# A change to a kernel

A Trainium2 kernel in raw Bass. Each change is traced through the code before it is run; then its result is given, and at the end why.

## The inputs

From the reference program:

~~~python
D_MODEL = 1024
BATCH = 1
SEQ = 1024
DEPTH = 1
HEAD_A = 64
N_HEADS_A = 8
C_A = N_HEADS_A * HEAD_A
R_DECAY = 64
R_ICLR = 64
R_VRES = 32
GN_EPS = HEAD_A * 1e-5
C_B = 512
CONV_W = 3
C_C = 512
POOL_WINDOWS = (2, 4, 8, 16)
N_POOL_GROUPS = 4
G_C = C_C // N_POOL_GROUPS
N_BRANCH = 3
BRANCH_W = 512
NORM_EPS = 1e-6
N_RWKV_IN = 4 * C_A + R_DECAY + R_ICLR
N_CONV_IN = 4 * C_B
N_POOL_IN = 2 * C_C
N_GATE_IN = N_BRANCH * D_MODEL
N_IN = N_RWKV_IN + N_CONV_IN + N_POOL_IN + N_GATE_IN
N_META = 16
CHUNK = 64
META_PAD = (-N_META) % CHUNK
N_FGROUPS = 4
FGROUP_DIM = 128
F_WIDTH = N_FGROUPS * FGROUP_DIM
N_HEADS = 8
HEAD_DK = 128
HEAD_DV = 128
QK_WIDTH = N_HEADS * HEAD_DK
V_WIDTH = N_HEADS * HEAD_DV
QKV_WIDTH = 2 * QK_WIDTH + V_WIDTH
CONV_K = 5
SPLIT_SIZES = (F_WIDTH, QKV_WIDTH, V_WIDTH, 4 * N_HEADS, D_MODEL, D_MODEL)
IN_WIDTH = sum(SPLIT_SIZES)
N_GROUPS = 8
EXPERTS_PER_GROUP = 8
N_EXPERTS = N_GROUPS * EXPERTS_PER_GROUP
TOP_K = 2
D_EXPERT = 256
def setup_inputs(seed=0):
    out = dict(first_inputs(seed))
    for name, value in second_inputs(seed + 1).items():
        if name != "x":
            out[name + "_2"] = value
    return out
def setup_inputs(seed=0):
    import zlib
    import numpy as np
    out = dict(_drawn_inputs(seed))
    spreads = {}
    factors = {'rwkv_w_up': 8.0,
     'rwkv_a0': 3.107,
     'rwkv_gn_b': 4.422,
     'a_log_bwd_2': 2.744,
     'out_norm_g_2': 3.628,
     'b_router_group_2': 17.89,
     'b_router_expert_2': 23.167}
    for name, (base, spread) in spreads.items():
        noise = np.random.default_rng([zlib.crc32(name.encode()), seed]).standard_normal(out[name].shape)
        drawn = base * np.exp(spread * noise) if base else spread * noise
        out[name] = jnp.asarray(drawn.astype(out[name].dtype))
    for name, factor in factors.items():
        out[name] = (out[name] * factor).astype(out[name].dtype)
    return out
~~~

## The kernel

This version passes the check below. Parts that the changes do not touch are left out, as marked.

~~~python
from contextlib import ExitStack, nullcontext
import itertools
import numpy as np
import concourse.bass as bass
from concourse import mybir
F32 = mybir.dt.float32
I32 = mybir.dt.int32
F32R = mybir.dt.float32r
ALU = mybir.AluOpType
ACT = mybir.ActivationFunctionType
AX = mybir.AxisListType
ds = bass.ds
P = 128
D = 1024
KT = D // P
EPS = 1e-6
SEQ = 1024
N_META = 16
LEN = SEQ + N_META
# ... lines 20 to 33 left out
HEADS = 8
DK = 128
F_W = 512
QKV_AT = F_W
Z_AT = QKV_AT + 3 * HEADS * DK
AB_AT = Z_AT + HEADS * DK
GF_AT = AB_AT + 4 * HEADS
IN2 = GF_AT + 2 * D
ROWS = 104
NCH = LEN // ROWS
HD = 2 * HEADS
OUT_TILES = SEQ // P
# ... lines 46 to 48 left out
N_GRP = 8
N_EXP = 64
# ... lines 51 to 63 left out
N_CHO = 4
# ... lines 65 to 86 left out
    def wait_turn(self, eng, turn):
        eng.wait_ge(self.sem, turn * self.n + 1)
# ... lines 89 to 92 left out
    def wait(self, eng, turn, *key):
        eng.wait_ge(self.sem, turn * self.n + self.value[key])
# ... lines 95 to 104 left out
class Stage:
# ... lines 106 to 114 left out
    def sb(self, name, shape, dt=F32):
        return self.ctx.enter_context(self.nc.sbuf_tensor(f"{self.name}_{name}_sb", shape, dt))
    def ps(self, name, shape, dt=F32):
        return self.ctx.enter_context(self.nc.psum_tensor(f"{self.name}_{name}_ps", shape, dt))
# ... lines 119 to 125 left out
        st = Stage(nc, ctx, name)
# ... lines 127 to 152 left out
class Stretch:
# ... lines 154 to 176 left out
    def column_of(self, i, u, width):
        column, turn = self.tiles[u % self.per]
        return ds(i * turn + (column + (turn if u == self.per else 0)), width)
    def load(self, sp, i, u, width=P, column=None):
        s = self.place(u)
        sp.wait_ge(self.w_split, self.number(i, u) + 1)
        at = self.column_of(i, u, width) if column is None else slice(column, column + width)
# ... lines 184 to 211 left out
    def split_in_parts(self, dve, i, u):
        s = self.place(u)
        w, hi, lo = self.w_sb[:, s, :, :], self.w_hi[:, s, :, :], self.w_lo[:, s, :, :]
# ... lines 215 to 266 left out
class NormOpening:
    XS, AHEAD = 4, 3
    def __init__(self, nc, src, rows, n_tiles, gain, ident_d, rms_d):
        st = self.sems = Stage(nc, None, "norm_opening")
        self.src, self.rows = src, rows
        self.gain_d, self.ident_d, self.rms_d = gain, ident_d, rms_d
        at = NORM_AT
        def placed(name, shape):
            nonlocal at
            here, at = at, at + -(-4 * int(np.prod(shape)) // 32) * 32
            return nc.alloc_sbuf_tensor_at(f"norm_opening_{name}_sb", [P, *shape], F32, offset=here)
        self.x_in = placed("x_in", [self.XS, D])
        self.gain = placed("gain", [D])
        self.ident = placed("ident", [P])
        self.rms_cols = placed("rms_cols", [2])
# ... lines 282 to 315 left out
def norm_project(nc, name, src, n_tok, rows, gain, stream, stretches, ident_d, rms_d, beside=None, opening=None):
    n_tiles = n_tok // rows
    h_hi, h_lo = stream.h_hi, stream.h_lo
    with ExitStack() as ctx:
        st = Stage(nc, ctx, name)
# ... lines 321 to 323 left out
        if opening:
            st.adopt(opening)
            assert nc.sbuf_base <= NORM_AT and (opening.XS, opening.AHEAD) == (XS, AHEAD)
            st.sb("opening", [P, (NORM_END - nc.sbuf_base) // 4])
            junk = st.sb("junk", [P, 2, D])
            ident, rms_cols, gain_sb, x_in, xn = opening.ident, opening.rms_cols, opening.gain, opening.x_in, opening.xn
# ... lines 330 to 332 left out
        else:
            ident = st.sb("ident", [P, P])
            rms_cols = st.sb("rms_cols", [P, 2])
# ... lines 336 to 472 left out
        def _(pe):
# ... lines 474 to 500 left out
            def multiply(tiles, i, u, width, after, at):
                begun = len(early) if tiles is first and isinstance(i, int) and i == u == 0 else 0
# ... lines 503 to 506 left out
        st = Stage(nc, ctx, "conv")
# ... lines 508 to 586 left out
        st = Stage(nc, ctx, "pool")
# ... lines 588 to 684 left out
def rwkv_prepare(nc, pT, prm, blockones_d, chunk_mask_d, ar_d, bk_d, v_d, wc_d, bonus_d, sz_d, tiles):
    columns, mu_lora, w_up, a_up = prm
    with ExitStack() as ctx:
        st = Stage(nc, ctx, "prep")
# ... lines 689 to 694 left out
        raw = st.sb("rkvz", [P, 4, 1 + N])
# ... lines 696 to 878 left out
        st = Stage(nc, ctx, "scan_opening")
# ... lines 880 to 892 left out
def rwkv_scan(nc, opening, wc_d, masks_d, yT_d, tiles):
    NP = CT
# ... lines 895 to 898 left out
    with ExitStack() as ctx:
        st = Stage(nc, ctx, "scan")
        masks = st.sb("masks", [P, 4, RC])
        assert SLOTS == opening.SLOTS and NP == CT
        ar, bk, vb = opening.ar, opening.bk, opening.v
        wc = st.sb("wc", [P, NP, RCH])
        S = st.sb("S", [P, 2, NP, RC])
        gb = st.sb("gb", [P, 2, NP, 2, RC])
# ... lines 907 to 915 left out
        U = st.sb("U", [P, NP, RC])
# ... lines 917 to 934 left out
        px = Plan(st.sem("pe_crossed"), [key for key in order if key != ("gv",)])
# ... lines 936 to 950 left out
        pr = Plan(st.sem("pe_recurred"), [("rhs",), ("U",), ("dS",), ("Y",)])
# ... lines 952 to 1223 left out
        def _(a):
# ... lines 1225 to 1228 left out
            def prepare(c, key):
                s = c % 2
                x, *w = key
                if x == "tok":
                    z, = w
                    if z == 0 and c >= 2:
                        pr.wait_turn(a, c - 1)
                        qr.wait_turn(a, c - 1)
                    (px if z else pe).wait(a, c, "v")
                    ac.step(a.activation(tok[:, s, pairs[z], :, :].rearrange("p a m t -> p m a t"),
                                         bank[:, A_B + z, 0:2 * HERE * RC].rearrange("p (m a t) -> p m a t", m=2, t=RC), ACT.Copy), *key)
                elif x == "v":
                    z, = w
                    (px if z else pe).wait(a, c, x)
# ... lines 1243 to 1254 left out
                else:
                    px.wait(a, c, *key)
# ... lines 1257 to 1263 left out
            for c in range(RCH):
# ... lines 1265 to 1270 left out
                pr.wait(a, c, "U")
                ar_.step(a.activation(U[:, :, :], region(R_B, 0, NP, RC), ACT.Copy), "U")
                upto("gv")
                pr.wait(a, c, "Y")
# ... lines 1275 to 1288 left out
        def _(g):
            go.begin(g)
            g.wait_ge(cst, 32)
            for c in range(RCH):
                for r in rounds:
                    dv.wait(g, c, "NT", r)
                    if r > 2:
                        px.wait(g, c, "P", r - 2)
                    elif r == 1 and c:
                        px.wait(g, c - 1, "P", ROUNDS)
                    go.step(g.tensor_tensor(nti[:, r % 2, :, :], nn[:, r % 2, pairs[1], 1, :],
                                            masks[:, EYE, :].unsqueeze(1).broadcast_to([P, HERE, RC]), ALU.add), "NT", r)
class MergeOpening:
    def __init__(self, nc, w):
        st = self.sems = Stage(nc, None, "merge")
        self.w = w.rearrange("(k p) d -> p k d", p=P)
        at = MERGE_AT
        def placed(name, shape, dt=F32):
            nonlocal at
            at += 4 * int(np.prod(shape))
            return nc.alloc_sbuf_tensor_at(f"merge_{name}_sb", [P, *shape], dt, offset=at - 4 * int(np.prod(shape)))
        self.y_hi = placed("y_hi", [CT, SEQ], F32R)
        self.y_lo = placed("y_lo", [CT, SEQ], F32R)
        self.wb = placed("wb", [2, CT, P])
# ... lines 1313 to 1320 left out
    def load(self, eng, yT):
        for k in range(CT):
            eng.dma_start(self.y_lo[:, k, :].bitcast(F32), yT[k * P:(k + 1) * P, :]).then_inc(self.y_ld[k], 16)
        for s in range(2):
            eng.dma_start(self.wb[:, s, :, :], self.w[:, :, s * P:(s + 1) * P]).then_inc(self.w_ld[s], 16)
def rwkv_finish(nc, yT_d, bonus_d, sz_d, gn_w, gn_b, blockmean_d, gn_eps_d, yaT, tiles, merge, ybT):
    with ExitStack() as ctx:
        st = Stage(nc, ctx, "fin")
# ... lines 1329 to 1445 left out
        def _(dve):
# ... lines 1447 to 1470 left out
            for j in range(CT):
                if j == 2:
                    for s in range(2):
                        dve.wait_ge(merge.w_ld[s], 16)
                        dve.tensor_copy(merge.wb_hi[:, s, :, :], merge.wb[:, s, :, :]).then_inc(merge.w_high, 1)
# ... lines 1476 to 1479 left out
def gate_merge_out(nc, name, n_tok, rows, branches, gates, w_out, post_gain, resid_in, resid_out, neghalf_d, copy=None, router=None,
                   experts=None, begun=None, ready_first=None, following=None):
# ... lines 1482 to 1485 left out
    kts = [w.shape[0] // P for w, _ in branches]
    with ExitStack() as ctx:
        st = Stage(nc, ctx, name)
        if ready_first:
            st.adopt(ready_first)
        KY = sum(kts)
        N0 = 1 if begun is not None else 0
        J0 = kts[0] if ready_first else sum(kts[:N0])
        RAW = 5 if router else 6
        if experts:
            y_hi, y_lo, raw = experts.y_hi, experts.y_lo, begun[1]
        else:
# ... lines 1498 to 1500 left out
            def placed(name, at, shape, dt=F32):
                return nc.alloc_sbuf_tensor_at(f"{name}_sb", [P, *shape], dt, offset=at)
            raw = placed("mix_raw", NORM_AT, [RAW, n_tok])
            gate = placed("mix_gate", NORM_AT + 4 * RAW * n_tok, [2, n_tok])
            stg_hi, stg_lo = (placed(f"mix_{n}", NORM_END + 4 * q * 2 * KT * rows, [2, KT, rows], F32R) for q, n in enumerate(("stg_hi", "stg_lo")))
            gain = placed("mix_gain", NORM_END + 16 * KT * rows, [D])
            assert NORM_END + 16 * KT * rows + 4 * D <= MERGE_AT
        if ready_first:
# ... lines 1509 to 1514 stand in the diff
        if experts:
            gate = st.sb("gate", [P, 2, n_tok])
        tmp = st.sb("tmp", [P, n_tok])
        acc = st.sb("acc", [P, n_tok]) if router else None
        mT = begun[0] if N0 else st.sb("mT", [P, KT, n_tok])
        neghalf = st.sb("neghalf", [P, 1])
# ... lines 1521 to 1524 left out
        if N0:
            wo_first_hi = st.sb("wo_first_hi", [P, J0, D], F32R)
            wo_first_lo = st.sb("wo_first_lo", [P, J0, D], F32R)
        elif ready_first:
# ... lines 1529 to 1539 left out
        if max(kts) == KT:
            stg_hi, stg_lo = wb_hi[:, :, :, 0:rows], wb_lo[:, :, :, 0:rows]
        if experts:
            res = st.sb("res", [P, 2, D])
        wo_raw = [raw[:, k, 0:D] for k in range(RAW)] + [res[:, s, :] for s in range(2)] + ([acc[:, 0:D]] if router else [])
        assert len(wo_raw) == KT
# ... lines 1546 to 1548 left out
        if router:
            assert post_gain is None and max(kts) == KT and n_tok >= D
            r_gain_d, w_rg, b_rg, w_re, b_re, ident_d, rms_d, hn_d, chosen, low_ids, low_ids_d = router
            ident = st.sb("ident", [P, P])
            rms_cols = st.sb("rms_cols", [P, 2])
# ... lines 1554 to 1631 left out
        wb_ld = st.sems("unit_weights_loaded")
# ... lines 1633 to 1640 left out
        merged = st.sem("merged_tile_ready")
# ... lines 1642 to 1659 left out
        def units(eng, step, first=True, opened=None, behind_first=None, spare=None, between=None):
            last = KT // 2 - 1
            for n in range(N0, NB):
# ... lines 1663 to 1665 left out
                lo, hi = int(n == N0), last - 1 if n else last
# ... lines 1667 to 1692 left out
        def _(sp):
            column = lambda i, s: ds(i * (2 * P) + s * P, P)
            def load_weights(n, i, s):
                sp.wait_ge(wb_split, number(n, i, s) + 1)
                sp.dma_start(wb[:, s, 0:kts[n], :],
                             branches[n][0].rearrange("(k p) d -> p k d", p=P)[:, :, column(i, s)]).then_inc(wb_ld[s], 16)
            def load_unit(unit, behind):
# ... lines 1700 to 1703 left out
                sp.dma_start(gate[:, s, :], gates[n][column(i, s), :]).then_inc(gate_ld[s], 16)
            def load_consts():
                if ready_first:
                    sp.wait_ge(ready_first.ya_stored, 16 * kts[-1])
# ... lines 1708 to 1714 left out
                        sp.dma_start(dst, src).then_inc(rt_ld, 16)
            for q in range(2 if N0 else 0):
                sp.sem_inc(wb_ld[q], N0 * KT // 2 * 16)
                sp.sem_inc(gate_ld[q], N0 * KT // 2 * 16)
            if ready_first:
# ... lines 1720 to 1725 stand in the diff
            if router:
                sp.wait_ge(merged, KT)
                wait_w_out(sp, KT)
                sp.dma_start(r_gain, row(r_gain_d)).then_inc(r_gain_ld, 16)
            for k in range(KT):
# ... lines 1731 to 1736 left out
            if experts:
                experts.load_consts(sp)
                sp.wait_ge(prod, n_units + 2)
                for e in range(2):
                    experts.load_gate_up(sp, e, e)
                    experts.load_down(sp, e, e)
# ... lines 1743 to 1752 left out
            if experts:
# ... lines 1754 to 1759 left out
        def _(pe):
            pe.sem_inc(prod, N0 * KT + 2)
# ... lines 1762 to 1839 left out
        def _(act):
            for q in stored:
                act.sem_inc(q, 16)
# ... lines 1843 to 1851 left out
            if N0:
                act.sem_inc(sig, N0 * KT)
                act.sem_inc(y_hi_rdy, J0)
                for j in range(J0 + RAW, KY):
                    load_y(j)
            elif ready_first:
                act.sem_inc(y_hi_rdy, J0)
                open_gate((0, 0, 0), None)
                act.wait_ge(ready_first.ya_stored, 16 * kts[-1])
# ... lines 1861 to 1908 left out
            def norm(i, s, take_before):
# ... lines 1910 to 1913 left out
                act.dma_start(hn_d[ds(i * (2 * rows) + s * rows, rows), :], hn[:rows, s, :]).then_inc(hn_st[s], 16)
# ... lines 1915 to 1951 left out
        def _(pool):
            if N0:
                pool.sem_inc(y_split_pool, low_by_pool(J0))
# ... lines 1955 to 1978 left out
            if router:
                pool.wait_ge(rt_ld, n_router)
                with pool.Fori(0, n_tiles // 2) as i:
                    for s in range(2):
                        pool.wait_ge(sq_rdy, 2 * i + s + 1)
                        pool.tensor_tensor(r_ms[:rows, s:s + 1], r_ssq[:rows, s:s + 1], rms_cols[:rows, 0:1], ALU.add).then_inc(r_ms_rdy, 1)
                        pool.wait_ge(r_ms_rdy, 2 * i + s + 1)
                        pool.tensor_tensor(r_rstd[:rows, s:s + 1], r_ms[:rows, s:s + 1], rms_cols[:rows, 1:2], ALU.pow).then_inc(r_rstd_rdy, 1)
        @block.vector
        def _(dve):
            dve.sem_inc(used, N0 * KT + 2)
            dve.sem_inc(o_rdy, 2)
            dve.sem_inc(staged, 2)
            units_ready = 2 if ready_first else N0 * KT
            dve.sem_inc(wb_split, units_ready + 2)
            if J0:
                dve.sem_inc(wb_hi_rdy, units_ready)
                dve.sem_inc(y_split, low_by_dve(J0))
# ... lines 1997 to 2195 left out
        st = Stage(nc, ctx, "qkv")
# ... lines 2197 to 2358 left out
def fourier_and_decays(p2T, tile_stored, chan_d, fold_d, yfT, alog_d, dtb_d, dirs_d, chunk_mask_d, gc_d, tot_d, etot_d, sc_d, meta_d):
    def beside(st, ident, bank, x_in, x_used, n_x):
        N, H, Q = LEN, LEN // 2, LEN // 4
# ... lines 2362 to 2431 left out
        def sync(sp):
# ... lines 2433 to 2446 left out
            def load_group(g):
# ... lines 2448 to 2450 left out
                sp.dma_start(f[:, :], p2T[g * P:(g + 1) * P, :]).then_inc(f_ld, 16)
# ... lines 2452 to 2469 left out
            sp.dma_start(meta_d, meta[:, :, :]).then_inc(stored, 16)
# ... lines 2471 to 2503 left out
        def scalar(s):
# ... lines 2505 to 2513 left out
            for use in uses[1:]:
# ... lines 2515 to 2538 left out
                elif k == CO:
                    yield window[use] + 1
                    s.wait_ge(y_rdy, 4 * g + 4)
                    s.dma_start(yfT[g * P:(g + 1) * P, :], yf[:, :]).then_inc(y_st, 16)
            yield END
            s.wait_ge(y_st, 16 * G)
        def vector(v):
# ... lines 2546 to 2563 left out
            def fold_group(g):
# ... lines 2565 to 2567 left out
                v.tensor_copy(plus[:, 0:H + 1:H], f[:, 0:H + 1:H]).then_inc(summed, 1)
                v.tensor_tensor(minus[:, 1:H], f[:, 1:H], f[:, N - 1:H:-1], ALU.subtract).then_inc(summed, 1)
# ... lines 2570 to 2578 left out
            def take_tokens(g, n):
# ... lines 2580 to 2585 left out
                if n == 0:
                    v.tensor_tensor(yf[:, 0:H + 1:2], sin[:, 0:Q + 1], cos[:, 0:Q + 1], ALU.add).then_inc(y_rdy, 1)
                    last = v.tensor_tensor(yf[:, N - 2:H:-2], cos[:, 1:Q], sin[:, 1:Q], ALU.subtract)
                else:
                    v.tensor_tensor(yf[:, 1:H:2], sin[:, 0:Q], cos[:, 0:Q], ALU.add).then_inc(y_rdy, 1)
# ... lines 2591 to 2614 left out
            assert c.n == 15
        return sync, tensor, scalar, vector
    return beside
class DeltaOpening:
    def __init__(self, nc, ctx, gc_d, etot_d, sc_d, dmask_d, strict_d, ident_d, eye_d, gout_d):
        st = Stage(nc, ctx, "dlt_opening")
        R, N = P, SEQ
        self.gc_d, self.etot_d, self.sc_d = gc_d, etot_d, sc_d
        self.ident = st.sb("ident", [P, P])
# ... lines 2624 to 2630 left out
        self.consts = ((self.dmask[:, :, :], dmask_d), (self.ident[:, :], ident_d), (self.strict[:, :], strict_d),
# ... lines 2632 to 2637 left out
        sp.dma_start(self.gcr[:, d, :], self.gc_d[hd:hd + 1, N_META:].broadcast_to([P, SEQ])).then_inc(self.gs_ld, 16)
        sp.dma_start(self.sc[:, h % 4, d, :, :].rearrange("t k c -> t (k c)"),
                     self.sc_d[hd:hd + 1, :, :].rearrange("a t k -> (a t) k")).then_inc(self.gs_ld, 16)
        sp.dma_start(self.et[:, h % 4, d, :], self.etot_d[hd:hd + 1, :].broadcast_to([P, DCH])).then_inc(self.gs_ld, 16)
    def load(self, sp):
        for dst, src in self.consts:
# ... lines 2644 to 2650 stand in the diff
    ROUNDS = 5
    part = (slice(0, CA), slice(CA, P))
    rows = (slice(0, CA), slice(CA, R))
    PLACES = 3 * NCH
    with ExitStack() as ctx:
        st = Stage(nc, ctx, "dlt")
        ident, dmask, strict, gout, eye = opening.ident, opening.dmask, opening.strict, opening.gout, opening.eye
# ... lines 2658 to 2662 left out
        behind_q = nc.sbuf_base
        vT = st.sb("vT", [P, N])
        MB_ROWS = 32
        NB_META = P // MB_ROWS
        MG = H // NB_META
# ... lines 2668 to 2672 left out
        km = st.sb("meta_kT", [P, H, MB_ROWS])
        vm = st.sb("meta_vT", [P, H, MB_ROWS])
        meta_mask = st.sb("meta_mask", [P, P])
        own_block = st.sb("own_block", [P, 2 * NB_META])
        if nc.sbuf_base < MERGED_AT:
            st.sb("room", [P, (MERGED_AT - nc.sbuf_base) // 4])
        behind_vtok = nc.sbuf_base
# ... lines 2680 to 2682 left out
        behind_qk = nc.sbuf_base
# ... lines 2684 to 2695 left out
        behind_p = nc.sbuf_base
        S = st.sb("S", [P, 2, 2, P])
        rh = st.sb("rh", [R, 2, P])
        U = st.sb("U", [R, 2, 2, P])
# ... lines 2700 to 2705 left out
        state0 = st.sb("state0", [P, H, P])
        fy_d, fw_d = first_branch
        FK = fw_d.shape[0] // P
        LIVE = SEQ
        pcs = pieces(LIVE)
# ... lines 2711 to 2725 stand in the diff
        gate = placed("unit_gate", w_at + 3 * 4 * 2 * FK * P, [3, LIVE])
        assert f_at + 3 * 4 * FK * LIVE <= behind_p - 4 * NCH * R * 2 and behind_vtok <= MERGED_AT and MERGED_AT + 4 * KT * LIVE <= behind_qk - 2 * 2 * 4 * NCH * R
        fy_ld = st.sems("first_branch_loaded", FK)
        fw_ld = st.sems("unit_weights_loaded")
        fg_ld = st.sems("unit_gate_loaded", 3)
# ... lines 2731 to 2738 left out
        next_ld = st.sem("next_branch_loaded")
        column = lambda u: slice(u * P, (u + 1) * P)
        def load_unit_weights(eng, u):
            eng.dma_start(fw_raw[:, u % 2, :, :], fw_d.rearrange("(k p) d -> p k d", p=P)[:, :, column(u)]).then_inc(fw_ld[u % 2], 16)
        def load_unit_gate(eng, u):
            eng.dma_start(gate[:, u % 3, :], first_gates[column(u), :]).then_inc(fg_ld[u % 3], 16)
# ... lines 2745 to 2770 left out
        TU = 2 * NCH // 4
        t_mats = lambda u: [(m // NCH, m % NCH) for m in range(4 * u, 4 * u + 4)]
        NG = len(GROUPS)
        hc = lambda g: range(g * NCH // 2, (g + 1) * NCH // 2)
        hs = lambda g: slice(g * NCH // 2, (g + 1) * NCH // 2)
        FILLS = [("kk", 0), ("qk", 0), ("kk", 1), ("qk", 1)]
# ... lines 2777 to 2794 left out
        pa = Plan(st.sem("pe_prepared"), [(x, g) for x in "vk" for g in range(NG)] + FILLS + [("T", u) for u in range(TU)])
# ... lines 2796 to 2804 left out
        pb = Plan(st.sem("pe_straight"), [x for x in pe_order if x[0] != "ym"])
        px = Plan(st.sem("pe_crossed"), [("n", z) for z in range(2)] + [x for x in pe_order if x[0] in ("NT", "P", "ym")])
        ab = Plan(st.sem("act_straight"), [("n", f) for f in range(NF)] + [("NT", *w) for w in powers] + [("pt", g) for g in halves])
        ax = Plan(st.sem("act_crossed"), [("NT", *w) for w in powers])
        vb = Plan(st.sem("dve_straight"), [("P", *w) for w in powers] + [("ym", g) for g in halves]
                  + [("w", g, d) for g in halves for d in dirs])
        vx = Plan(st.sem("dve_crossed"), [("pc", z) for z in range(2)] + [("P", *w) for w in powers])
        gb = Plan(st.sem("pool_inverted"), [("pc", 0)] + [("p", d, x) for d in dirs for x in halves])
# ... lines 2813 to 2815 left out
        pr = Plan(st.sem("pe_recurred"), [(x, k, d) for k in range(NCH) for x in ("KS", "U", "dS", "O") for d in dirs
# ... lines 2817 to 2890 left out
        def _(sp):
# ... lines 2892 to 2901 left out
            def load_v(h):
                if h:
                    pa.wait(sp, h - 1, "v", NG - 1)
                if h >= 3:
                    sp.wait_ge(gs_ld, 96 * h + 96)
                sp.dma_start(vT[:, :], vT_d[h * P:(h + 1) * P, N_META:]).then_inc(v_ld, 16)
            def load_k(h):
                if h >= 3:
                    pr.wait_turn(sp, h - 2)
                    sp.wait_ge(v_ld, 16 * h + 16)
                    sp.wait_ge(z_ld, 16 * (h - 3) + 16)
                sp.dma_start(kT[:, h % 3, :], kT_d[h * P:(h + 1) * P, N_META:]).then_inc(k_ld[h % 3], 16)
                if h >= 3:
                    sp.wait_ge(k_ld[h % 3], 32 * (h // 3) + 16)
                sp.dma_start(qT[:, h % 3, :], qT_d[h * P:(h + 1) * P, N_META:]).then_inc(k_ld[h % 3], 16)
            def load_z(h):
                if h:
                    sp.wait_ge(stored, 16 * h)
                sp.dma_start(zT[:, :], p2T[Z_AT + h * P:Z_AT + (h + 1) * P, N_META:]).then_inc(z_ld, 16)
            def store_y(h):
                vd.wait(sp, h, "y", NG - 1)
                sp.dma_start(ydT[h * P:(h + 1) * P, N_META:], zT[:, :]).then_inc(stored, 16)
# ... lines 2924 to 2928 left out
            load_k(2)
            load_z(0)
            load_decays(2)
            load_v(2)
            for h in range(H):
# ... lines 2934 to 2946 stand in the diff
                        load_unit_gate(sp, u)
                if h:
                    store_y(h - 1)
                    load_z(h)
                if h + 3 < H:
                    load_k(h + 3)
            pr.wait_turn(sp, H)
# ... lines 2954 to 2962 stand in the diff
                plan.begin(t)
            t.wait_ge(cst, opening.n_cst)
            def prepare(h):
                s = h % 3
                def bank_free(x, g):
# ... lines 2968 to 2974 left out
                    elif TASKS[i] in FILLS:
# ... lines 2976 to 2978 left out
                for x, src in (("v", vT[:, :]), ("k", kT[:, s, :])):
                    for g in range(NG):
# ... lines 2981 to 2984 left out
                        elif (x, g) == ("k", 0):
                            t.wait_ge(k_ld[s], 32 * (h // 3) + 32)
                        for j, c in chunks(g):
                            last = t.transpose(bank[:R, bank_of(h, x, g), j * P:(j + 1) * P], src[:, tk(c)], ident[:, :])
                        pa.step(last, x, g)
# ... lines 2990 to 2998 left out
                for u in range(TU):
                    yield a_place["T", u] if h else PLACES
                    if u:
                        aa.wait(t, h, "T", u - 1)
# ... lines 3003 to 3007 left out
            def invert(h):
# ... lines 3009 to 3021 left out
                for f in range(NF):
                    yield b_place["n", f]
                    if f == 0:
                        va.wait(t, h, *FILLS[-1], 1)
                        ab.wait_turn(t, h)
                        vb.wait_turn(t, h)
# ... lines 3028 to 3034 left out
                def product(i):
# ... lines 3036 to 3039 left out
                    if i:
                        vb.wait(t, h, "P", *powers[i - 1])
                        vx.wait(t, h, "P", *powers[i - 1])
                    if r == 1:
                        gb.wait(t, h, "pc", 0)
# ... lines 3045 to 3069 left out
                for g in halves:
                    yield b_place["pt", g]
                    vb.wait(t, h, "P", *powers[-1])
# ... lines 3073 to 3085 left out
                for g in halves:
                    yield b_place["w", g]
                    ab.wait(t, h, "pt", g)
                    vb.wait(t, h, "ym", g)
# ... lines 3090 to 3093 left out
            def recur(h, beside):
                s3, s = h % 3, h % 2
                before = lambda k, d: S[:, (k - 1) % 2, d, :] if k else state0[:, h, :]
                for k in range(NCH):
# ... lines 3098 to 3110 left out
                    if k == 0:
                        if h == 0:
                            t.wait_ge(pp_zero, 1)
                        vb.wait(t, h, "w", 1, 1)
                        gb.wait(t, h, "p", 1, 1)
# ... lines 3116 to 3121 left out
                    if k == 0:
                        aa.wait(t, h, "T", TU - 1)
# ... lines 3124 to 3138 left out
            def finish(h):
                for g in range(NG):
# ... lines 3141 to 3143 left out
                    else:
# ... lines 3145 to 3147 left out
                        else:
                            aa.wait_turn(t, H)
# ... lines 3150 to 3153 left out
            def merge():
                for u in range(KT):
                    for n, (a, w) in enumerate(pcs):
                        q = NPC * u + n
                        yield part_place[2 * q]
                        if q == 0:
                            t.wait_ge(fy_low, FK // 2)
                            t.wait_ge(fy_low_pool, FK // 2)
# ... lines 3162 to 3210 left out
        def _(v):
# ... lines 3212 to 3218 left out
            def prepare(h):
                s = h % 2
                for d, x in pairs:
                    for z in halves:
                        yield a_place["gap", d, x, z]
                        if (d, x, z) == (*pairs[0], 0):
                            v.wait_ge(gs_ld, 96 * h + 96)
                            pa.wait_turn(v, h)
# ... lines 3227 to 3233 left out
                for x, g in FILLS:
                    yield fill_place[x, g]
                    for d in dirs:
                        to = nt0[:R, s, d, cs(g), 0:R] if x == "kk" else dd[:, d, cs(g), :]
                        ga.wait(v, h, "strict", d, half_of[g])
                        pa.wait(v, h, x, g)
                        va.step(v.tensor_tensor(to, to, slot(R, g, bank_of(h, x, g))[:R], ALU.mult), x, g, d)
            def invert(h):
                s, s4 = h % 2, h % 4
                wide = lambda k: eye[:, :].unsqueeze(1).broadcast_to([P, k, CA])
                for z in range(2):
                    yield sum_place["n", z]
                    px.wait(v, h, "n", z)
                    if z == 0:
                        pb.wait_turn(v, h)
                        gb.wait_turn(v, h)
                    c = cross[z]
                    vx.step(v.tensor_tensor(pc[:, NCH + c.start:NCH + c.stop, :], blocks((NT_B[1], P_B[1])[z], len(c)), wide(len(c)), ALU.add), "pc", z)
                for r, u in powers:
                    yield sum_place["P", r, u]
                    k = len(unit(u))
                    pb.wait(v, h, "P", r, u)
                    if r == 1:
                        gb.wait(v, h, "pc", 0)
                    vb.step(v.tensor_tensor(pc[:, us(u), :], pc[:, us(u), :], blocks(P_B[0], k), ALU.add), "P", r, u)
                    px.wait(v, h, "P", r, u)
                    vx.step(v.tensor_copy(pc[:, us(u, 1), :], blocks(P_B[1], k)), "P", r, u)
                for g in halves:
                    yield sum_place["ym", g]
                    px.wait(v, h, "ym", g)
                    vb.step(v.tensor_copy(ym[:, hs(g), :], blocks(P_B[g], NCH // 2)), "ym", g)
                for g in halves:
                    yield sum_place["w", g]
                    if h >= 2:
                        pr.wait_turn(v, h - 1)
                    for d in dirs:
                        to, of = rows[d], rows[1 - d]
                        w = of.stop - of.start
                        pb.wait(v, h, "w", g)
# ... lines 3273 to 3277 left out
            def recur(h, beside):
                s3, s4, s = h % 3, h % 4, h % 2
                def outputs(k):
                    intra = bank[:R, O_B, 0:2 * P].rearrange("r (d c) -> r d c", c=P)
                    pr.wait(v, h, "O", k, 1)
# ... lines 3283 to 3305 left out
                for k in range(NCH):
                    for d in dirs:
                        if has_state(k, d):
                            c = chunk(k, d)
                            pr.wait(v, h, "KS", k, last_dir(k))
# ... lines 3311 to 3316 left out
                    if k < NCH - 1:
                        for d in dirs:
                            c = chunk(k, d)
                            pr.wait(v, h, "dS", k, 1)
# ... lines 3321 to 3339 left out
            def merge():
                for k in (1, 3):
                    yield FIRST_AT - 4 + k
                    v.wait_ge(fy_high, k + 1)
                    v.tensor_tensor(f_lo[:, k, :], f_raw[:, k, :], f_hi[:, k, :].bitcast(F32), ALU.subtract).then_inc(fy_low, 1)
                for u in range(KT):
                    for n, (a, w) in enumerate(pcs):
# ... lines 3347 to 3351 left out
                        v.tensor_tensor(merged[:, u, a:a + w], gate[:, u % 3, a:a + w], bank[:, NT_B[0] + q % MB, 0:w], ALU.mult).then_inc(f_used, 1)
# ... lines 3353 to 3378 left out
        def _(a_):
# ... lines 3380 to 3383 left out
            a_.dma_start(gmr[:, :, :].rearrange("p g (b t) -> p (g b) t", t=MB_ROWS)[:, :, 0:N_META],
                         opening.gc_d[0:H, 0:N_META].unsqueeze(0).broadcast_to([P, H, N_META])).then_inc(m_ld, 16)
            for b in range(NB_META):
                a_.dma_start(mcol[b * MB_ROWS:b * MB_ROWS + N_META, :, :], meta_d[b::NB_META, :, :].rearrange("g t q -> t g q")).then_inc(m_ld, 16)
            a_.dma_start(meta_mask[:, :], meta_mask_d).then_inc(m_ld, 16)
            a_.dma_start(own_block[:, 0:NB_META], own_block_d).then_inc(m_ld, 16)
            a_.dma_start(km[:, :, 0:N_META], by_head(kT_d)).then_inc(m_ld, 16)
            a_.dma_start(vm[:, :, 0:N_META], by_head(vT_d)).then_inc(m_ld, 16)
            def prepare(h):
                s = h % 3
                def by_tokens(x, g):
                    pa.wait(a_, h, x, g)
                    if (x, g) == ("k", 0) and h >= 2:
                        gk.wait_turn(a_, h - 1)
                    if (x, g) == ("v", 0) and h >= 3:
                        pr.wait_turn(a_, h - 2)
# ... lines 3400 to 3409 left out
                for u in range(TU):
                    yield copy_place["T", u] if h else PLACES
                    pa.wait(a_, h, "T", u)
                    aa.step(a_.activation(qkT[:, s, :, :, :].rearrange("r d c t -> r (d c) t")[:, 4 * u:4 * u + 4, :],
                                          bank[:R, A_B, 0:4 * R].rearrange("p (c w) -> p c w", w=R), ACT.Copy), "T", u)
            def invert(h):
                for f in range(NF):
                    yield take_place["n", f]
                    pb.wait(a_, h, "n", f)
# ... lines 3419 to 3431 left out
                for g in halves:
                    yield take_place["pt", g]
                    pb.wait(a_, h, "pt", g)
# ... lines 3435 to 3440 left out
            def recur(h, beside):
                s4, s = h % 4, h % 2
                for k in range(NCH):
                    beside(3 * k)
                    pr.wait(a_, h, "U", k, 1)
                    ar.step(a_.activation(U[:, k % 2, :, :], bank[:R, U_B, 2 * P:4 * P].rearrange("r (d c) -> r d c", c=P), ACT.Copy), "U", k)
                    beside(3 * k + 1)
                    if 0 < k < NCH // 2:
                        if k == 1 and h >= 2:
                            pd.wait_turn(a_, h - 1)
                        for d in dirs:
                            c = chunk(k, d)
                            pr.wait(a_, h, "O", k, 1)
# ... lines 3454 to 3462 left out
            def finish(h):
                yield take_place["square"]
                vr.wait_turn(a_, h + 1)
                ar.wait(a_, h, "squares", NCH - 2)
                ad.step(squares(h, NCH - 1), "square")
# ... lines 3468 to 3473 stand in the diff
                    yield unit_place[u] - 2
                    a_.wait_ge(fw_ld[u % 2], 16 * (u // 2) + 16)
                    if u >= 2:
                        a_.wait_ge(f_prod, NPC * (u - 1))
                    a_.activation(fw_hi[:, u % 2, :, :], fw_raw[:, u % 2, :, :], ACT.Copy).then_inc(fw_high, 1)
                    yield unit_place[u]
# ... lines 3480 to 3516 left out
        def _(g_):
# ... lines 3518 to 3520 left out
            def prepare(h):
                s = h % 2
                for d, x in pairs:
# ... lines 3524 to 3526 left out
                    if h >= 2:
                        pb.wait_turn(g_, h - 1)
# ... lines 3529 to 3533 left out
            def invert(h):
# ... lines 3535 to 3537 left out
                pb.wait_turn(g_, h)
                px.wait_turn(g_, h)
                gb.wait_turn(g_, h)
                gb.step(g_.tensor_tensor(pc[:, 0:NCH, :], nn[:, 0, 0:NCH, 0, :], eye[:, :].unsqueeze(1).broadcast_to([P, NCH, CA]), ALU.add), "pc", 0)
                kds = [("kd", d, x) for x in halves for d in dirs]
                def decayed(place):
                    while kds and pool_place[kds[0]] <= place:
# ... lines 3545 to 3547 left out
                        if h >= 2:
                            pr.wait_turn(g_, h - 1)
# ... lines 3550 to 3558 left out
                for d in dirs:
# ... lines 3560 to 3562 left out
                    (vx if d else vb).wait(g_, h, "P", ROUNDS, NU - 1)
                    if h >= 2:
                        pr.wait_turn(g_, h - 1)
                    for x in halves:
                        p = rows[x]
                        n = p.stop - p.start
                        gb.step(g_.tensor_tensor(pp[p, s, d, :, p], pc[p, d * NCH:(d + 1) * NCH, 0:n],
# ... lines 3570 to 3579 left out
            def merge():
                for k in (0, 2):
                    yield FIRST_AT - 5 + k
                    g_.wait_ge(fy_high, k + 1)
                    g_.tensor_tensor(f_lo[:, k, :], f_raw[:, k, :], f_hi[:, k, :].bitcast(F32), ALU.subtract).then_inc(fy_low_pool, 1)
                for u in range(KT):
                    yield unit_place[u] - 2
                    g_.wait_ge(fw_high, u + 1)
                    g_.tensor_tensor(fw_lo[:, u % 2, :, :], fw_raw[:, u % 2, :, :], fw_hi[:, u % 2, :, :].bitcast(F32), ALU.subtract).then_inc(fw_low, 1)
            windows(prepare, invert, lambda h, beside: None, finish, merge, nothing)
MERGED_AT = 104608
NORM_AT, NORM_END = 128576, 162112
# ... lines 3592 to 3597 stand in the diff
        KY, M = 8, D_EXP // P
        Y, O, GU, DN = KY * SEQ, KT * D // 2, 2 * KT * D_EXP, M * D
        self.wg_d, self.wu_d, self.wd_d = wg_d, wu_d, wd_d
        base = nc.sbuf_base
        merged_at = (MERGED_AT - base) // 4
        st.sb("arena", [P, merged_at + KT * SEQ])
        def placed(name, at, shape, dt=F32):
            return nc.alloc_sbuf_tensor_at(f"ex_opening_{name}_sb", [P, *shape], dt, offset=base + 4 * at)
        self.y_hi, self.y_lo = (placed(f"y_{part}", n * Y, [KY, SEQ], F32R) for n, part in enumerate(("hi", "lo")))
        down_at = 2 * Y
        assert base + 4 * merged_at == MERGED_AT and down_at + N_RAW * SEQ <= merged_at
        gate_up_at = [O, Y + O, merged_at, merged_at + GU, 0, Y]
        assert GU <= O and O + GU <= Y and down_at + 2 * DN + D <= merged_at and 2 * GU <= KT * SEQ
        self.gate_up = [placed(f"gate_up{n}", at, [2, KT, D_EXP]) for n, at in enumerate(gate_up_at)]
        self.down = [placed(f"down{n}", down_at + n * DN, [M, D]) for n in range(2)]
        self.y_out = placed("y", down_at + 2 * DN, [2, D // 2])
        assert SEQ * D // P <= 2 * GU and 2 * SEQ * D // P <= down_at
        self.summed_up = placed("summed_up", merged_at, [SEQ // P, D])
        self.taken_back = placed("taken_back", 0, [SEQ // P, 2, D])
        self.ident = st.sb("ident", [P, P])
# ... lines 3618 to 3620 left out
        self.before = st.sb("before", [P, P])
# ... lines 3622 to 3626 left out
        self.consts = [(self.ident[:, :], cst_d["ident"]), (self.iota[:, :], cst_d["iota"].broadcast_to([P, P])), (self.part[:, :], cst_d["part"]),
# ... lines 3628 to 3665 left out
def expert_blocks(nc, chosen, low_ids, opening, cst_d, hn_d, y_d, resid2, gain_d, out):
    with ExitStack() as ctx:
        st = Stage(nc, ctx, "ex")
        R, NT = P, OUT_TILES
# ... lines 3670 to 3676 left out
        H = D // 2
        assert M == 2 and 2 * BT == P
        ident, iota, part, wanted = opening.ident, opening.iota, opening.part, opening.wanted
        before, ones, asg_id = opening.before, opening.ones, opening.asg_id
# ... lines 3681 to 3724 left out
        rms_cols = st.sb("rms_cols", [P, 2])
# ... lines 3726 to 3798 left out
        def done(i, b, before=0):
            return i * TURN + (b + 1 + before)
        def pair(i, q, before=0):
# ... lines 3802 to 3827 left out
        def _(sp):
# ... lines 3829 to 3861 left out
            sp.dma_start(rms_cols[:, :], cst_d["rms_cols"]).then_inc(norm_ld, 16)
# ... lines 3863 to 4318 left out
def build(nc, t, c, out):
# ... lines 4320 to 4334 left out
    with ExitStack() as kept_ctx:
# ... lines 4336 to 4343 left out
        at = GATE_AT
# ... lines 4345 to 4356 left out
        assert at == N_IN
    gates = [pT[GATE_AT + n * D:GATE_AT + (n + 1) * D, :] for n in range(3)]
    wb = t["w_branch"][0]
    ys = (yaT, ybT, ycT)
    norm_opening = NormOpening(nc, resid, ROWS, NCH, t["norm1_g_2"][0], c["ident"], c["rms_cols"])
    gate_merge_out(nc, "mix1", SEQ, P, [(wb[n], ys[n]) for n in (1, 2, 0)], [gates[n] for n in (1, 2, 0)],
                   t["w_out"][0], t["post_norm_w"][0], x, resid[N_META:, :], c["neghalf"],
                   copy=(resid[0:N_META, :], t["meta_tokens_2"]), ready_first=merge_opening, following=norm_opening)
    p2T = scratch("p2T", [IN2, LEN])
    qT_d, kT_d, vT_d, ydT = (scratch(n, [HEADS * DK, LEN]) for n in ("qT", "kT", "vT", "ydT"))
    yfT = scratch("yfT", [F_W, LEN])
# ... lines 4368 to 4371 left out
    meta_d = scratch("meta", [HEADS, N_META, 3])
    resid2 = scratch("resid2", [SEQ, D])
    opening_ctx = ExitStack()
    opening = DeltaOpening(nc, opening_ctx, gc_d, etot_d, sc_d, c["dmask"], c["strict"], c["ident"], c["eye_blocks"], t["out_norm_cols"])
    with ExitStack() as kept_ctx:
        kept = [kept_ctx.enter_context(nc.sbuf_tensor(f"in2_{n}_sb", [P, KT, LEN], F32R)) for n in ("h_hi", "h_lo")]
        stream = Projection(nc, kept_ctx, "in2", kept, LEN, t["w_in_2"][0], p2T)
        head_turns = HEADS // 2
        norm_project(nc, "in2n", resid, LEN, ROWS, t["norm1_g_2"][0], stream,
                     [(stream.stretch(1, (AB_AT, 1)), 4 * HEADS, 0), (stream.stretch(Z_AT // (2 * P), (0, 2)), P, None)], c["ident"], c["rms_cols"],
                     fourier_and_decays(p2T, stream.wait_stored, c["chan"], c["folded"], yfT, t["a_log_cols"], t["dt_bias_cols"], c["dirs"],
                                        c["chunk_mask2"], gc_d, tot_d, etot_d, sc_d, meta_d), norm_opening)
        heads_qkv(nc, p2T, t["conv2_taps_cols"], c["ones"], c["rms_cols"], qT_d, kT_d, vT_d,
# ... lines 4385 to 4393 stand in the diff
        chosen = logits_ctx.enter_context(nc.sbuf_tensor("chosen_sb", [P, OUT_TILES, N_GRP + N_CHO], F32))
        low_ids = logits_ctx.enter_context(nc.sbuf_tensor("low_ids_sb", [P, N_EXP], F32))
        opening = ExpertOpening(nc, logits_ctx, c, t["w_gate_e_2"][0], t["w_up_e_2"][0], t["w_down_e_2"][0])
        gate_merge_out(nc, "mix2", SEQ, P, [(t["w_fourier_2"][0], yfT[:, live]), (t["w_delta_2"][0], ydT[:, live])],
                       [p2T[GF_AT:GF_AT + D, live], p2T[GF_AT + D:, live]], t["w_out_2"][0], None, resid[live, :], resid2, c["neghalf"],
                           router=(t["norm2_g_2"][0], t["w_router_group_2"][0], t["b_router_group_2"][0], t["w_router_expert_2"][0],
                                   t["b_router_expert_2"][0], c["ident"], c["rms_cols"], hn_d, chosen, low_ids, c["low_ids"]), experts=opening, begun=(merged, y_raw))
        expert_blocks(nc, chosen, low_ids, opening, c, hn_d, y_d, resid2, t["final_norm_g_2"], out)
def kernel(**inputs):
    import concourse.bacc as bacc
    from concourse.bass_utils import run_bass_kernel_spmd
    nc = bacc.Bacc("TRN2", target_bir_lowering=False, num_devices=1)
    given = {k: np.ascontiguousarray(v) for k, v in inputs.items()}
    arrays, t, c = {}, {}, {}
    for aps, prefix, values in ((t, "in_", {**given, **laid_out(given)}), (c, "const_", constants())):
        for name, a in values.items():
# ... lines 4410 to 4416 left out
~~~

## The check

Each version is built for the chip and then run in the instruction-level simulator with its race detector on. The run must end, and the outputs must be finite and agree with the reference within bounds. A version can fail by a data race, a semaphore race, a deadlock, NaN or inf, wrong values, a read of memory that it has not written, or a refusal by the build. The simulator fills memory that was never written with NaN and refuses most reads of bytes that still belong to an earlier tile.

## Change 1, to the kernel above

~~~diff
--- before.py
+++ after.py
@@ -1509,6 +1509,7 @@
             assert n_tok == D and max(kts) == kts[0]
             wb, wb_hi, wb_lo = ready_first.wb, ready_first.wb_hi, ready_first.wb_lo
         else:
+            assert not N0 or nc.sbuf_base == WB_AT, nc.sbuf_base
             wb = st.sb("wb", [P, 2, max(kts), P])
             wb_hi = st.sb("wb_hi", [P, 2, max(kts), P], F32R)
             wb_lo = st.sb("wb_lo", [P, 2, max(kts), P], F32R)
@@ -1720,6 +1721,8 @@
                 for q in wb_ld:
                     sp.sem_inc(q, 16)
                 load_weights(0, 1, 0)
+            elif N0:
+                sp.sem_inc(wb_ld[0], 16)
             else:
                 load_weights(N0, 0, 0)
             units(sp, load_unit, opened=load_consts)
@@ -2644,7 +2647,7 @@
             sp.dma_start(dst, src).then_inc(self.cst, 16)
         for d in range(2):
             self.load_decays(sp, 0, d)
-def delta_scan(nc, p2T, qT_d, kT_d, vT_d, opening, meta_d, meta_mask_d, own_block_d, ydT, first_branch, first_gates, merged, next_raw):
+def delta_scan(nc, p2T, qT_d, kT_d, vT_d, opening, meta_d, meta_mask_d, own_block_d, ydT, first_branch, first_gates, merged, next_raw, next_w, next_w_d):
     R, N, H = P, SEQ, HEADS
     NCH, GROUPS = DCH, ((0, 4), (4, 4))
     CA = 64
@@ -2711,15 +2714,16 @@
         NPC = len(pcs)
         MB = 4
         PARTS = 2 * NPC * KT
-        behind_last = [PLACES + 4] * 10 + [PLACES + 6] * 4 + [PLACES + 7] * PARTS
-        FIRST_AT = 10
+        behind_last = [PLACES + 4] * 10 + [PLACES + 6] + [PLACES + 9] * PARTS
+        FIRST_AT = 6
         part_place = (list(range(FIRST_AT, PLACES)) + behind_last)[:PARTS]
         unit_place = [part_place[2 * NPC * u] for u in range(KT)]
         def placed(name, at, shape, dt=F32):
             return nc.alloc_sbuf_tensor_at(f"dlt_{name}_sb", [P, *shape], dt, offset=at)
         f_at = behind_qk - 2 * 4 * LIVE
-        f_raw, f_hi, f_lo = (placed(f"first_{n}", f_at + m * 4 * FK * LIVE, [FK, LIVE], dt)
-                             for m, (n, dt) in enumerate((("raw", F32), ("hi", F32R), ("lo", F32R))))
+        f_raw, f_hi, f_lo = (placed(f"first_{n}", at, [FK, LIVE], dt)
+                             for n, at, dt in (("raw", behind_vtok, F32), ("hi", f_at + 4 * FK * LIVE, F32R), ("lo", f_at + 8 * FK * LIVE, F32R)))
+        assert 4 * FK * LIVE == 4 * 2 * NCH * R + 4 * 2 * NCH * P
         w_at = behind_q
         fw_raw, fw_hi, fw_lo = (placed(f"unit_{n}", w_at + m * 4 * 2 * FK * P, [2, FK, P], dt)
                                 for m, (n, dt) in enumerate((("raw", F32), ("hi", F32R), ("lo", F32R))))
@@ -2934,13 +2938,17 @@
                 if h + 3 < H:
                     load_decays(h + 3)
                     load_v(h + 3)
+                if h + 2 == H:
+                    pa.wait(sp, H - 1, "T", TU - 1)
+                    pb.wait_turn(sp, H - 1)
+                    px.wait_turn(sp, H - 1)
+                    for k in range(FK):
+                        sp.dma_start(f_raw[:, k, :], fy_d[k * P:(k + 1) * P, :]).then_inc(fy_ld[k], 16)
                 if h + 1 == H:
                     pr.wait_turn(sp, h)
                     vb.wait(sp, h, "w", 1, 1)
                     gb.wait(sp, h, "p", 1, 1)
                     gk.wait(sp, h, "kd", 1, 1)
-                    for k in range(FK):
-                        sp.dma_start(f_raw[:, k, :], fy_d[k * P:(k + 1) * P, :]).then_inc(fy_ld[k], 16)
                     for u in range(2):
                         load_unit_weights(sp, u)
                     for u in range(3):
@@ -2954,9 +2962,10 @@
             vr.wait_turn(sp, H)
             for k in range(N_RAW):
                 sp.dma_start(next_raw[:, k, :], ydT[k * P:(k + 1) * P, N_META:]).then_inc(next_ld, 16)
+            sp.dma_start(next_w[:, :, :], next_w_d.rearrange("(k p) d -> p k d", p=P)[:, :, column(0)]).then_inc(next_ld, 16)
             store_y(H - 1)
             sp.wait_ge(stored, 16 * H)
-            sp.wait_ge(next_ld, 16 * N_RAW)
+            sp.wait_ge(next_ld, 16 * N_RAW + 16)
         @block.tensor
         def _(t):
             for plan in (pa, pb, px, pr, pd):
@@ -3468,6 +3477,10 @@
             def merge():
                 for k in range(FK):
                     yield FIRST_AT - 6 + k + k // 2
+                    if k == 0:
+                        pr.wait_turn(a_, H - 1)
+                        vb.wait(a_, H - 1, "w", 1, 1)
+                        gb.wait(a_, H - 1, "p", 1, 1)
                     a_.wait_ge(fy_ld[k], 16)
                     a_.activation(f_hi[:, k, :], f_raw[:, k, :], ACT.Copy).then_inc(fy_high, 1)
                 for u in range(KT):
@@ -3592,6 +3605,7 @@
 SB_END = 229344
 MERGE_AT = SB_END - 4 * (2 * CT * SEQ + 6 * CT * P)
 N_RAW = 5
+WB_AT = 139552
 class ExpertOpening:
     def __init__(self, nc, ctx, cst_d, wg_d, wu_d, wd_d):
         st = Stage(nc, ctx, "ex_opening")
@@ -4385,9 +4399,11 @@
                   stream.stretch(head_turns, (Z_AT, HEADS // head_turns), (GF_AT, 2 * KT // head_turns), start=N_META), opening)
     merged = nc.alloc_sbuf_tensor_at("merged_sb", [P, KT, SEQ], F32, offset=MERGED_AT)
     y_raw = nc.alloc_sbuf_tensor_at("y_raw_sb", [P, N_RAW, SEQ], F32, offset=MERGED_AT - 4 * N_RAW * SEQ)
+    next_w = nc.alloc_sbuf_tensor_at("next_unit_weights_sb", [P, KT, P], F32, offset=WB_AT)
     live = slice(N_META, LEN)
     with opening_ctx:
-        delta_scan(nc, p2T, qT_d, kT_d, vT_d, opening, meta_d, c["meta_mask"], c["own_block"], ydT, (yfT[:, live], t["w_fourier_2"][0]), p2T[GF_AT:GF_AT + D, live], merged, y_raw)
+        delta_scan(nc, p2T, qT_d, kT_d, vT_d, opening, meta_d, c["meta_mask"], c["own_block"], ydT, (yfT[:, live], t["w_fourier_2"][0]), p2T[GF_AT:GF_AT + D, live], merged, y_raw,
+                   next_w, t["w_delta_2"][0])
     hn_d = scratch("hn", [SEQ, D])
     y_d = scratch("y", [2 * SEQ, D])
     with ExitStack() as logits_ctx:
~~~

### Trace

1. The diff, in order.
- `gate_merge_out`: an assert that `nc.sbuf_base == WB_AT` when N0; with N0, the load of the first unit's weights becomes `sp.sem_inc(wb_ld[0], 16)`.
- `delta_scan` gains `next_w`, `next_w_d`.
- `behind_last` and `FIRST_AT` (10 to 6) move the merge parts in issue order.
- `f_raw` moves to `behind_vtok`; `f_hi` and `f_lo` keep their addresses; a size assert is added.
- The `f_raw` DMAs move from SP's trip h=7 to h=6, with waits on `pa`, `pb`, `px`.
- A ninth-tile DMA into `next_w` on `next_ld`; the final wait becomes 96.
- ACT's merge gains three waits before its first `f_hi`.
- `WB_AT = 139552`, and `next_w` is placed there.

2. Is the asserted address plausible? The arena ends at MERGED_AT + 4*8*1024 = 104608 + 32768 = 137376. 139552 - 137376 = 2176 bytes, which fits four [P,P] tiles (2048) plus four 32-byte small ones; `ident`, `iota` and `before` are visible, and the rest is left out. `gate` and `tmp` come after `wb`, and with experts the raw tiles are taken from `begun`. The exact equality rests on left-out lines; nothing printed contradicts it.

3. Do shape and contents match? kts are 4 and 8, so `wb` is [P,2,8,128] and slot 0 is its first 4096 bytes. `next_w` is [P,8,128], the same bytes. The replaced load was `load_weights(1, 0, 0)`: `branches[1]` is `w_delta_2`, column 0, slot 0. The new DMA takes `next_w_d` = `w_delta_2`, `column(0)` = 0:128, with the same rearrange. Same data.

4. The bytes are read as `wb` but written as `next_w`. Both are fixed addresses, and the DMA's completion is waited for by `sp.wait_ge(next_ld, 16 * N_RAW + 16)`: 5 + 1 DMAs give 96. All must land for 96, so the shared semaphore does no harm here. No printed write touches 139552..143648 between the blocks. The Trainium skill does not say how an overlaid SBUF name is treated; by address the data is there.

5. Counts of `wb_ld`. Both slots start with N0*KT//2*16 = 64. Slot 0 then gets 16, making 80, as the completed DMA did. The next DMA into slot 0 goes through `sp.wait_ge(wb_split, number(n, i, s) + 1)` in `load_weights`, so it follows the split of the preloaded unit. The increment is on the same SP queue, and no DMA on that semaphore is then in flight. Slot 1 is unchanged.

6. Is `next_w` free in delta_scan? `room` pads to MERGED_AT, so `behind_vtok` is 104608 when padding applies. The assert needs 137376 <= `behind_qk` - 16384, so `behind_qk` is at least 153760. If 2680 to 2682 hold `dd` (8192), `nt0` (16384) and `qkT` (3*8192), the sum is 49152 and gives exactly 153760. `qkT` slot 1 is then 137376..145568, head 7's slot (7%3 = 1), and it contains `next_w`. The DMA follows `pr.wait_turn(sp, H)`: `wait_ge(sem, H*n + 1)`, all recurrences of heads 0 to 7. PE has read the last qkT by then, and ACT wrote it before PE read it. `f_hi` starts at 145568 + 16384 = 161952 and does not meet `next_w`. Closed on that layout.

7. What does the new `f_raw` cover? 4*4*1024 = 16384 bytes, 104608..120992. The assert writes it as 4*2*NCH*R + 4*2*NCH*P = 8192 + 8192: `dd` is indexed `[:, d, cs(g), :]` without a slot, `nt0` as `[:R, s, d, ...]`. This reads as `dd` plus `nt0` slot 0. The order of these tiles is left out; were `nt0` first, its slot 1 would be hit too.

8. Are `dd` and `nt0` slot 0 dead? The DMA waits `pa` for ("T", 3) of head 7; TU = 2*8//4 = 4, so this is the last transpose into `qkT`, and `dd` has no later head. `nt0` slot 0 belongs to head 6 (6%2 = 0). `pb.wait_turn(sp, 7)` and `px.wait_turn(sp, 7)` mean heads 0 to 6 are inverted, both straight and crossed. Head 7 uses slot 1, 120992..129184. DVE's masking writes to slot 0 precede PE's reads through the plans. Closed for the inferred layout.

9. Does `merged` now overwrite live `f_raw`? `merged` units 0 to 3 share those bytes. PE at q == 0 waits `fy_low` >= 2 and `fy_low_pool` >= 2. DVE splits k = 1, 3 and Pool k = 0, 2; each reads `f_raw[:, k]` after `f_hi[:, k]`. Thus all four raw rows are read by ACT and by the splitter before the first product, and DVE writes `merged` from that product's bank. Closed by those two waits.

10. Can SP's new wait at h = 6 deadlock? It stands before `store_y(5)` and `load_z(6)`. Preparing head 7 needs `load_k(7)` and `load_v(7)`, both issued in trip 4, and decays 7, also trip 4. Inverting head 6 needs no z. The output of head 5 uses z 5, loaded in trip 5. Nothing in what is waited for needs z 6 or the store of 5.

11. ACT's `f_hi` used to be protected transitively by the raw DMA, which followed `pr.wait_turn(7)`, `vb` w, `gb` p and `gk` kd. Now the DMA is earlier and ACT itself waits on three: `pr.wait_turn(a_, 7)`, ("w",1,1) and ("p",1,1) of head 7. Does the missing `gk` wait matter? Pool's kd reads the token form of k and writes kd. Head 7's kd is live for its recurrence, so it cannot lie in the region. The token k buffer would matter only if it lay between `behind_qk` + 8192 and + 40960; those declarations are left out. `fw_raw` and `gate` at `behind_q` still come after `gk.wait(sp, h, "kd", 1, 1)`. No printed line places the token buffer under `f_hi`.

12. `f_lo` on DVE and Pool follows `fy_high`, hence ACT's waits. The upper end of the region stays under `behind_p` - 8192, keeping pp slot 1 for head 7; slot 0 was last read by recurrence 6, covered by `pr.wait_turn` 7.

13. Places. `FIRST_AT` = 6: ACT at 0, 1, 3, 4; Pool at 1, 3; DVE at 3, 5; PE's part 0 at 6. Unit 0 is at 6, its weights step at 4, after f_hi's last place 4. All non-decreasing. NPC = 2 and PARTS = 32: 18 places 6..23, ten at 28, one at 30, three at 33. Unit starts are 6, 10, 14, 18, 22, 28, 28, 30. On PE, the `f_hi` inputs come from ACT at places 0 to 4, whose waits (recurrence 6, inversion 7) belong to earlier work. `windows` and END are left out, so draining of place 33 cannot be seen; the old list went to 31 and merge positions were already list-driven. Cross-engine order stays guarded by the bank and unit semaphores.

14. Weighing. Counts, data, reuse of `merged` over `f_raw`, and SP progress close. The riskiest access is the early `f_raw` DMA over `dd` and `nt0` slot 0, closed by `pa.wait(sp, H - 1, "T", TU - 1)` with the two `wait_turn(sp, H - 1)`. The residual risks are the unseen tile order, the dropped kd wait (a race if wrong), and the asserted address (a build refusal if wrong). The forecast is that the version passes.

Verdict before the run: it passes the check (chance of passing: 73 in 100).

### Result

The version read memory that it had not written, or went out of bounds.

~~~text
RuntimeError: Attempt to read data for sbuf tensor mix2_wb_sb (id: 234) accessed memory that's potentially conflicting with
  - next_unit_weights_sb_16055 (line 4402, 
~~~

## Trying a fix

The read is of `mix2_wb_sb` (id 234); the bytes belong to `next_unit_weights_sb_16055`, allocated at line 4402. The message is cut after that. `delta_scan` writes 139552..143648 through `next_w`. With N0, `sp.sem_inc(wb_ld[0], 16)` replaces the DMA that wrote slot 0 of `wb`, so the first split reads those bytes through another tensor and the simulator refuses it. Equal addresses do not carry ownership across. The added lines that set it off are that increment, the DMA into `next_w` and the `next_w` allocation. `merged` and `y_raw` avoid this because their own handles arrive in `begun`. A repair must give writer and reader one handle. Widening `next_w` to both slots and using it as `wb` covers every reader, printed or not, while `st.sb("wb", ...)` still reserves the space.

~~~diff
--- before.py
+++ after.py
@@ -1510,6 +1510,8 @@
             wb, wb_hi, wb_lo = ready_first.wb, ready_first.wb_hi, ready_first.wb_lo
         else:
-            assert not N0 or nc.sbuf_base == WB_AT, nc.sbuf_base
+            assert not N0 or (nc.sbuf_base == WB_AT and max(kts) == KT), nc.sbuf_base
             wb = st.sb("wb", [P, 2, max(kts), P])
+            if N0:
+                wb = begun[2]
             wb_hi = st.sb("wb_hi", [P, 2, max(kts), P], F32R)
             wb_lo = st.sb("wb_lo", [P, 2, max(kts), P], F32R)
@@ -2963,5 +2965,5 @@
             for k in range(N_RAW):
                 sp.dma_start(next_raw[:, k, :], ydT[k * P:(k + 1) * P, N_META:]).then_inc(next_ld, 16)
-            sp.dma_start(next_w[:, :, :], next_w_d.rearrange("(k p) d -> p k d", p=P)[:, :, column(0)]).then_inc(next_ld, 16)
+            sp.dma_start(next_w[:, 0, :, :], next_w_d.rearrange("(k p) d -> p k d", p=P)[:, :, column(0)]).then_inc(next_ld, 16)
             store_y(H - 1)
             sp.wait_ge(stored, 16 * H)
@@ -4400,5 +4402,5 @@
     merged = nc.alloc_sbuf_tensor_at("merged_sb", [P, KT, SEQ], F32, offset=MERGED_AT)
     y_raw = nc.alloc_sbuf_tensor_at("y_raw_sb", [P, N_RAW, SEQ], F32, offset=MERGED_AT - 4 * N_RAW * SEQ)
-    next_w = nc.alloc_sbuf_tensor_at("next_unit_weights_sb", [P, KT, P], F32, offset=WB_AT)
+    next_w = nc.alloc_sbuf_tensor_at("next_unit_weights_sb", [P, 2, KT, P], F32, offset=WB_AT)
     live = slice(N_META, LEN)
     with opening_ctx:
@@ -4414,5 +4416,5 @@
                        [p2T[GF_AT:GF_AT + D, live], p2T[GF_AT + D:, live]], t["w_out_2"][0], None, resid[live, :], resid2, c["neghalf"],
                            router=(t["norm2_g_2"][0], t["w_router_group_2"][0], t["b_router_group_2"][0], t["w_router_expert_2"][0],
-                                   t["b_router_expert_2"][0], c["ident"], c["rms_cols"], hn_d, chosen, low_ids, c["low_ids"]), experts=opening, begun=(merged, y_raw))
+                                   t["b_router_expert_2"][0], c["ident"], c["rms_cols"], hn_d, chosen, low_ids, c["low_ids"]), experts=opening, begun=(merged, y_raw, next_w))
         expert_blocks(nc, chosen, low_ids, opening, c, hn_d, y_d, resid2, t["final_norm_g_2"], out)
 def kernel(**inputs):
~~~

The preload and every use of `wb` in mix2 now go through one tensor, as with `y_raw`. The reservation stays 2*8*128*4 = 8192 bytes, so later addresses and all counts are unchanged. Slot 1 is not written in `delta_scan`; mix2 loads it first. Remaining risks are a left-out line that unpacks `begun` as two items, and a race or wrong value later than this read that the refusal hid. A pass is likely. Chance of passing: 85 in 100.

The patched version passed the check.

The run confirms that one handle for the preload and its readers makes the check pass; the patched version was not run on a chip. Addresses, data and waits are as before, so the patch only quiets the check, and it gives up no part of the change. That "the first split" makes the refused read, and that "mix2 loads it first" for slot 1, rest partly on left-out lines. The new size assert was not tested alone.

## Why change 1 failed

The rule comes from the check's text, "refuses most reads of bytes that still belong to an earlier tile". Before the change, `load_weights(N0, 0, 0)` wrote slot 0 through `wb` itself, so those bytes belonged to the tensor that was read.

On a chip the same bytes would be read. The load is waited for by `sp.wait_ge(next_ld, 16 * N_RAW + 16)`, the full count, which the DMA page of the Trainium skill takes as landed data. For this fault only the checker objects (not run).

The trace in hindsight. Step 4 had the fault in hand: "The bytes are read as `wb` but written as `next_w`." It closed on "by address the data is there", although the check itself states that most reads of bytes still belonging to an earlier tile are refused. Equal addresses were assumed to suffice.

The printed code showed the contrast. Data carried over from `delta_scan` keeps its handle: `mT = begun[0] if N0 else st.sb("mT", [P, KT, n_tok])` and `y_hi, y_lo, raw = experts.y_hi, experts.y_lo, begun[1]`, while `begun=(merged, y_raw)` left `next_w` out. Step 14 then omitted the name change from its residual risks.

Step 1 calls the new load a "ninth-tile DMA"; it is the sixth on `next_ld`, after N_RAW = 5, as step 4 counts. The possible build refusal in steps 2 and 14 did not occur, since the run reached the read. The counts of steps 5 and 13 hold. The patched version leaves the early `f_raw` load as it was.

To carry over. When a load is moved into an earlier block and the later block reads the bytes at the same fixed offset, check that the reader uses the very tensor handle the load wrote; under this checker an assert that the addresses agree does not make the read legal.
